# A change to a kernel

A Trainium2 kernel in raw Bass. Each change is traced through the code before it is run; then its result is given, and at the end why.

## The inputs

From the reference program:

~~~python
D_MODEL = 1024
BATCH = 1
SEQ = 512
DEPTH = 1
N_META = 16
HEAD_DIM = 64
SWA_Q_HEADS = D_MODEL // (2 * HEAD_DIM)
SWA_KV_HEADS = max(SWA_Q_HEADS // 4, 1)
SWA_GROUP = SWA_Q_HEADS // SWA_KV_HEADS
FOX_HEADS = D_MODEL // (2 * HEAD_DIM)
SWA_Q_W = SWA_Q_HEADS * HEAD_DIM
SWA_KV_W = SWA_KV_HEADS * HEAD_DIM
FOX_W = FOX_HEADS * HEAD_DIM
D_MIX = SWA_Q_W + FOX_W
OFF_QA = SWA_Q_W
OFF_KA = OFF_QA + SWA_KV_W
OFF_VA = OFF_KA + SWA_KV_W
OFF_QB = OFF_VA + FOX_W
OFF_KB = OFF_QB + FOX_W
OFF_VB = OFF_KB + FOX_W
D_PROJ = OFF_VB + FOX_HEADS
WINDOW = 128
BLOCK = 128
N_BUCKETS = 32
MAX_DISTANCE = 128
D_FF = -(-8 * D_MODEL // (3 * 256)) * 256
EPS = 1e-6
NEG_INF = -1e30
DEPTH_2 = 2
CONF_WIDTH = 512
CONF_KERNEL = 31
SC_WIDTH = 512
SC_KERNEL = 3
MLA_HEADS = 8
QK_NOPE = 64
QK_ROPE = 32
V_HEAD = 64
Q_LORA = 384
KV_LORA = 256
MLA_WIDTH = MLA_HEADS * V_HEAD
ROPE_THETA = 10000.0
Q_BLOCK = 128
N_BRANCH = 3
LN_EPS = 1e-5
RMS_EPS = 1e-6
ADA_SCALE = 0.5
def setup_inputs(seed=0):
    out = dict(first_inputs(seed))
    for name, value in second_inputs(seed + 1).items():
        if name != "x":
            out[name + "_2"] = value
    return out
def setup_inputs(seed=0):
    import zlib
    import numpy as np
    out = dict(_drawn_inputs(seed))
    spreads = {}
    factors = {'sinks': 8.0,
     'b_ada_2': 4.742,
     'conv_a_w_2': 3.335,
     'conv_a_b_2': 8.0,
     'ln_a_g_2': 8.0,
     'ln_a_b_2': 8.0,
     'w_a_out_2': 3.112,
     'q_norm_g_2': 8.0,
     'kv_norm_g_2': 8.0,
     'w_uq_2': 8.0,
     'w_ukv_2': 5.327,
     'w_c_out_2': 5.282}
    for name, (base, spread) in spreads.items():
        noise = np.random.default_rng([zlib.crc32(name.encode()), seed]).standard_normal(out[name].shape)
        drawn = base * np.exp(spread * noise) if base else spread * noise
        out[name] = __import__('jax').numpy.asarray(drawn.astype(out[name].dtype))
    for name, factor in factors.items():
        out[name] = (out[name] * factor).astype(out[name].dtype)
    return out
~~~

## The kernel

This version passes the check below. Parts that the changes do not touch are left out, as marked.

~~~python
import math
from contextlib import ExitStack
import numpy as np
import concourse.bass as bass
from concourse import mybir
ALU = mybir.AluOpType
ACT = mybir.ActivationFunctionType
AX = mybir.AxisListType
F32 = mybir.dt.float32
F32R = mybir.dt.float32r
I32 = mybir.dt.int32
P = 128
T = 512
NM = 16
D = 1024
KD = D // P
DH = 64
HEADS = 8
FF = 2816
KF = FF // P
NB = T // P
# ... lines 22 to 39 left out
ROW_W, ROW_M = 384, 272
# ... lines 41 to 43 left out
V_LAG, V_LAB = V_CAB + KC, V_CAB + 2 * KC
# ... lines 45 to 54 left out
    def add(self, k=1):
# ... lines 56 to 64 left out
class Chain:
    def __init__(self, eng, sem, base=0):
        self.eng, self.sem, self.base, self.n = eng, sem, base, 0
# ... lines 68 to 73 left out
    def link(self, ins):
        self.need(self.mark(ins))
# ... lines 76 to 80 left out
SPREADS1 = 4
SQUARES2 = 5 + KC + KD + 2
# ... lines 83 to 95 stand in the diff
    n1 = KD * (Q2_TILES + QA_TILES)
    if i < n1:
        t = i // KD
        return t, i % KD, KD, S_Q2 + t // 2, t % 2
    t = (i - n1) // 4
    return Q2_TILES + QA_TILES + t, (i - n1) % 4, 4, S_OF + t // 4, t % 4
def tiles_ended(j):
# ... lines 103 to 129 stand in the diff
        base = (nc.sbuf_base + 31) // 32 * 32
        at = [base]
        def sb_at(name, shape, dt, offset):
            assert offset + 4 * int(np.prod(shape[1:])) <= nc.sbuf_usable_end // 32 * 32, name
            return nc.alloc_sbuf_tensor_at(name, shape, dt, offset=offset)
        def sb(name, shape, dt=F32, offset=None):
            if offset is not None:
                at[0] = offset
            t = sb_at(name, shape, dt, at[0])
            at[0] += (4 * int(np.prod(shape[1:])) + 31) // 32 * 32
            return t
        def sem(name):
            return ctx.enter_context(nc.semaphore(name))
        h = sb("h", [P, KD, T])
        o_xh = at[0]
        Xh1 = sb("Xh1", [P, KD, NM + T], F32R)
        Xh = sb_at("Xh", [P, KD, T], F32R, o_xh)
        o_xl = at[0]
        Xl1 = sb("Xl1", [P, KD, NM + T], F32R)
        Xf1 = sb_at("Xf1", [P, KD, NM + T], F32, o_xl)
        Xl = sb_at("Xl", [P, KD, T], F32R, o_xl)
        Xf = sb_at("Xf", [P, KD, T], F32, o_xl)
        o_wlo = at[0]
        w_raw = sb("w_raw", [P, NBUF, SLOT])
        w_lo = sb_at("w_lo", [P, NBUF, SLOT], F32R, o_wlo)
        o_whi = at[0]
        w_hi = sb("w_hi", [P, NBUF, SLOT], F32R)
        ident = sb("ident", [P, P])
        ones = sb("ones", [P, P])
        mask = sb("mask", [P, NM + 384 + P])
# ... lines 160 to 164 left out
        pos = sb_at("pos", [P, T], I32, at[0])
        rope_q = sb("rope_q", [P, T])
        o_sq = at[0]
        sq = sb("sq", [P, 2, T])
        acc = sb("acc", [P, T])
        R = sb("R", [P, T])
        tmp = sb("tmp", [P, 2, T])
# ... lines 172 to 178 stand in the diff
        warm = sb("warm", [P, 1])
# ... lines 180 to 186 stand in the diff
        def in_phase(offset):
            return offset + (o_whi - offset) % 256
        R0 = at[0] = in_phase(at[0])
        o_qb = at[0]
        Qb = sb("Qb", [P, HEADS, T])
        Qa = sb("Qa", [P, 4, T])
# ... lines 193 to 199 stand in the diff
        o_fox = [in_phase(o_kb + 8 * (NM + T) * i) for i in range(4)]
        assert all(o + 8 * T <= o_kb + 8 * (NM + T) * (i + 1) for i, o in enumerate(o_fox))
        fox_h = [sb_at(f"fox_h{i}", [P, T], F32R, o_fox[i]) for i in range(4)]
        fox_l = [sb_at(f"fox_l{i}", [P, T], F32R, o_fox[i] + 4 * T) for i in range(4)]
# ... lines 204 to 211 stand in the diff
        PTm = sb("PTm", [P, 2, 2 * P], offset=o_p + 15040)
        o_end = at[0]
        brow = sb_at("brow", [P, HEADS, ROW], F32, o_qb)
        assert 4 * HEADS * ROW <= 4 * (HEADS + 4) * T
        tabb_hi = sb("tabb_hi", [33, HEADS, P], F32R, offset=o_p)
        o_hot = at[0]
        onehot = sb("onehot", [33, ROW])
        onehot_r = sb_at("onehot_r", [33, ROW], F32R, o_hot)
        tabb_lo = sb("tabb_lo", [33, HEADS, P], F32R)
        assert at[0] <= o_end
# ... lines 222 to 227 left out
        wf_hi = sb("wf_hi", [P, KD, 8], F32R)
        wf_lo = sb("wf_lo", [P, KD, 8], F32R)
# ... lines 230 to 236 stand in the diff
        y = sb("y", [P, KD, T])
        act_h = sb("act_h", [P, 4, T], F32R)
# ... lines 239 to 241 left out
        sgate = sb_at("sgate", [P, 2, T], F32, R0 + KF * 4 * T + 4 * D)
        ada_prod = sb("ada_prod", [P, D], offset=R0 + KF * 4 * T)
        Q = sb("Q", [P, HEADS, T], offset=R0)
        K = sb("K", [P, HEADS, T])
        Vc = sb("Vc", [P, NB, T])
        o_pc = at[0]
        Pc = sb("Pc", [P, tri(NB) * P])
        PTc = [sb("PTc0", [P, tri(NB) * P]), sb_at("PTc1", [P, tri(NB) * P], F32, o_sq + 4 * T)]
        o_yc = at[0]
        yc_h = sb("yc_h", [P, KC, T], F32R)
        yc_l = sb("yc_l", [P, KC, T], F32R)
        o_cg = at[0]
        cg = sb("cg", [P, KC, T])
        o_ain = at[0]
# ... lines 256 to 263 left out
        assert at[0] <= o_cg
        cacc = sb("cacc", [P, KC, T], offset=R0)
        o_bx = at[0]
        bx = sb("bx", [P, KC, CB - 1 + T])
        o_yb = at[0] = in_phase(at[0])
        yb_h = sb("yb_h", [P, KC, T], F32R)
        yb_l = sb("yb_l", [P, KC, T], F32R)
        o_m = at[0]
        btmp = sb("btmp", [P, 4, T])
        assert at[0] <= o_yc
        m = sb("m", [P, KD, T], offset=o_m)
        assert at[0] <= o_yc
# ... lines 276 to 282 left out
        ps = ctx.enter_context(nc.psum_tensor("ps", [P, 8 * T], F32))
        def bank(b, n=T, p0=0, p1=P, c0=0):
            return ps[p0:p1, b * T + c0:b * T + c0 + n]
        def vec(L, c):
            return vec2[:, bass.ds(L, 1), c]
        B_O, B_ST = 6, 7
# ... lines 289 to 302 left out
        bank_read = [sem("bank_read0"), sem("bank_read1")]
# ... lines 304 to 331 left out
        f_log = sem("f_log")
        ls_done = sem("ls_done")
# ... lines 334 to 347 stand in the diff
        brow_out = sem("brow_out")
        bias_in = sem("bias_in")
        s_full = sem("s_full")
        max_done = sem("max_done")
        exp_done = sem("exp_done")
        p_done = sem("p_done")
        t_full = sem("t_full")
        pt_done = sem("pt_done")
        pv_done = sem("pv_done")
        o_hi = sem("o_hi")
        o_lo = sem("o_lo")
# ... lines 359 to 388 left out
        scratch = nc.dram_tensor("bias_scratch", (HEADS, P * ROW + ROW), F32, kind="Internal").ap()
# ... lines 390 to 392 left out
        def _(sp):
# ... lines 394 to 406 left out
            sp.wait_ge(out_done, 128)
        @block.gpsimd
# ... lines 409 to 415 stand in the diff
            pool.wait_ge(x_in[3], 16)
            for dst, src in ((mask, "mask"), (vec2, "vec2"), (ropec, "ropec"), (cum_tri, "cum_tri")):
                view = dst[:, :, :] if len(dst.shape) == 3 else dst[:, :]
                pool.dma_start(view, a[src]).then_inc(consts_in, 16)
            pool.dma_start(bfb[:, :], a["b_forget"].partition_broadcast(P)).then_inc(consts_in, 16)
            pool.dma_start(sinkb[:, :], a["sinks"].partition_broadcast(P)).then_inc(consts_in, 16)
            pool.dma_start(pos[:, :], a["positions"].partition_broadcast(P)).then_inc(pos_in, 16)
            def add_up(n, norm, tiles):
# ... lines 424 to 426 left out
                (first, s0, c0), (second, s1, c1) = tiles[:2]
                pool.wait_ge(s0, c0)
                pool.wait_ge(s1, c1)
                nc.gpsimd.tensor_tensor(acc[:, :], first, second, ALU.add).then_inc(sq_added, 2)
                for j, (src, ready, count) in enumerate(tiles[2:]):
# ... lines 432 to 434 left out
            def squares(k0, n, ready):
                return [(sq[:, (k0 + j) % 2, :], sq_ready, ready + (j + 1)) for j in range(n)]
            for i in range(2):
                heads = slice(HEADS // 2 * i, HEADS // 2 * (i + 1))
                pool.wait_ge(brow_done, heads.stop)
                pool.dma_start(scratch[heads, 0:P * ROW].rearrange("h (p r) -> p h r", r=ROW), brow[:, heads, :]
                               ).then_inc(brow_out, 16)
            pool.wait_ge(brow_out, 32)
            nc.gpsimd.memset(Qb[DH:P, :, :], 0.0).then_inc(rows_zero, 1)
# ... lines 444 to 453 stand in the diff
            pool.dma_start(Qb[65:66, :, :], ncum[:, NM:NM + T]).then_inc(aug_in, 16)
            pool.wait_ge(slot_done, S_OW + 1)
# ... lines 456 to 463 left out
            for L in range(LAYERS):
# ... lines 465 to 472 left out
                nc.gpsimd.tensor_copy(K[DH:P, :, :], krope[DH:P, 0:1, :].to_broadcast([DH, HEADS, T])
# ... lines 474 to 484 left out
        def _(pe):
# ... lines 486 to 548 left out
            HALF = (NM + T) // 2
# ... lines 550 to 568 left out
            nc.tensor.matmul(bank(B_O, NM), ones[:, :], accm[:, :], start=True, stop=True).then_inc(meta_full, 1)
# ... lines 570 to 596 left out
            nc.tensor.transpose(bank(5, P, 0, NM), va[:, 0:NM], ident[:, :]).then_inc(va_turned, 1)
# ... lines 598 to 609 left out
            for g in (3, 4):
                split_ready(g)
                for t in range(NB):
                    if g == 3 and t % 2 == 0:
                        pe.wait_ge(bank_read[t // 2], fills.f[t // 2].val())
                    for kk in range(4):
                        k = 4 * (g - 3) + kk
                        whi, wlo = w(g, kk * T, T)
                        c = slice(NM + t * P, NM + (t + 1) * P)
# ... lines 619 to 622 left out
                if g == 3:
                    pe.wait_ge(brow_done, HEADS)
                    fills.take(0)
                for kk in range(4):
                    k = 4 * (g - 3) + kk
                    whi, wlo = w(g, kk * T, T)
                    last = mm3(bank(4, T, 0, NM), Xh1[:, k, 0:NM], Xl1[:, k, 0:NM], whi, wlo, k == 0, k == KD - 1)
                last.then_inc(slot_done, 1)
                if g == 3:
                    pe.wait_ge(ls_done, 1)
                    nc.tensor.matmul(bank(B_O, NM, 0, 8), ls[0:NM, NB, :], cum_tri[0:NM, 0:NM], start=True, stop=True)
                    nc.tensor.matmul(bank(B_ST, T, 0, 8), ls[0:NM, NB, :], cum_tri[0:NM, NM:NM + T], start=True,
                                     stop=False)
                    for t in range(NB):
                        last = nc.tensor.matmul(bank(B_ST, T - P * t, 0, 8, c0=P * t), ls[:, t, :],
# ... lines 638 to 642 left out
                pair_tile(5, j, fills, None, Xh1[:, :, NM:NM + T], Xl1[:, :, NM:NM + T], 1 - j
                          ).then_inc(tile_full if j == 0 else slot_done, 1)
# ... lines 645 to 652 stand in the diff
                        last = nc.tensor.matmul(buffer(j, T, T), q, Kb[:, hd, NM:NM + T], start=True, stop=True)
# ... lines 654 to 669 stand in the diff
                    pe.wait_ge(pt_done, j - 1)
                if j == 4:
                    pe.wait_ge(bank_read[1], q1_fill)
                if j == FOX_BATCHES // 2:
                    for b in range(2):
                        pe.wait_ge(bank_read[b], q2_fills[b])
# ... lines 676 to 720 stand in the diff
            done = 0
            def dense(until):
                nonlocal done
                for i in range(done, until):
# ... lines 725 to 731 left out
                    else:
                        if tile == Q2_TILES + QA_TILES:
                            pe.wait_ge(o_lo, k + 1)
# ... lines 735 to 740 left out
            def window_step(k, tiles):
                pe.wait_ge(o_lo, 4 + k + 1)
                for j in tiles:
                    if k == 0 and j < 2:
                        wait_fill(fills, j)
                    whi, wlo = w(S_OW, k * T + j * P)
# ... lines 747 to 753 stand in the diff
            pe.wait_ge(bank_read[0], fills.f[0].val())
            q1_fill = fills.f[1].val()
            scores(0)
            scores(1)
# ... lines 758 to 763 stand in the diff
                if j == BATCHES - 1:
# ... lines 765 to 772 stand in the diff
                window_step(k, (2, 3))
# ... lines 774 to 784 left out
            def two_slots(g, ready, b0, norm=None):
                split_ready(g)
                for k in range(KD):
# ... lines 788 to 790 left out
                    for i in range(4):
                        if i == 2:
                            split_ready(g + 1, k // 2)
                        if norm is not None and k == KD - 1 and i == 3:
                            spread(norm + 1, B_O)
# ... lines 796 to 799 left out
            keep_busy(2, bank(B_O), T)
            token_sums(1, 2 * KD - 1, (KD - 1,), B_ST)
            keep_busy(1, bank(B_O), T)
            spread(2, 5)
            keep_busy(3, bank(B_O), T)
# ... lines 805 to 826 left out
            def down_slot(q):
# ... lines 828 to 834 left out
                if q < KF // 2 - 1:
                    for kk in range(2):
                        pe.wait_ge(al_done, 2 * q + kk + 1)
# ... lines 838 to 864 left out
            def half_sums(L, c):
                n0, n1 = (FILL1[b] + FILL2 * (L + 1) - 1 + c for b in range(2))
# ... lines 867 to 869 left out
                pe.wait_ge(bank_read[1], n1)
# ... lines 871 to 1056 left out
        def _(sc):
            def act_(o_, i_, f, **kw):
                return nc.scalar.activation(o_, i_, f, **kw)
# ... lines 1060 to 1072 left out
            def root(norm, e=0):
                sc.wait_ge(sum_full, norm + 1)
                act_(R[:, :], bank(B_ST), ACT.Sqrt, bias=eps[:, e:e + 1]).then_inc(rt_done, 1)
            def hi(dst, n, k, src=None):
                sc.wait_ge(t_ready, n + 1)
                act_(dst, tmp[:, k % 2, :] if src is None else src, ACT.Copy).then_inc(hi_done, 1)
# ... lines 1079 to 1090 left out
            def bias_row(hd):
                sc.wait_ge(brow_full, hd + 1)
                act_(brow[:, hd, 0:ROW_W], bank(4, ROW_W), ACT.Copy)
                act_(brow[:, hd, ROW_W:ROW], bank(5, ROW_M), ACT.Copy).then_inc(brow_done, 1)
            def token_root(norm, b):
                sc.wait_ge(sum_full, norm + 1)
                act_(rs[:, :], bank(b, NB), ACT.Sqrt, bias=eps[:, 0:1]).then_inc(rt_done, 1)
            sc.wait_ge(init_done, 1)
            act_(warm[:, :], eps[:, 0:1], ACT.Sqrt)
            for j in range(KD):
                sc.wait_ge(x_in[j // 2], 16)
                square(h[:, j, :], j, j)
                if j == 1:
                    sc.wait_ge(meta_in, 32)
                    act_(sqm[:, :, :], metaT[:, :, :], ACT.Square, scale=D ** -0.5).then_inc(meta_sq, 1)
                    act_(wf_hi[:, :, :], wf[:, :, :], ACT.Copy).then_inc(wf_ready, 1)
                if j == 5:
                    sc.wait_ge(meta_full, 1)
                    act_(Rm[:, :], bank(B_O, NM), ACT.Sqrt, bias=eps[:, 0:1]).then_inc(meta_rt, 1)
# ... lines 1110 to 1113 left out
            for j in range(KD):
                hi(Xh1[:, j, :], j, j, Xf1[:, j, :])
# ... lines 1116 to 1127 stand in the diff
            slot_hi(2)
            sc.wait_ge(logits_full, 1)
            act_(cum[:, 0:HALF], bank(B_O, HALF, 0, 8), ACT.Copy)
            act_(cum[:, HALF:2 * HALF], bank(B_ST, HALF, 0, 8), ACT.Copy).then_inc(logits_read, 1)
            def keys_read(s, j):
                full(tf, s, j == 1)
                for e in range(2):
                    hd = 4 * (s - 1) + 2 * j + e
                    for half in range(2):
                        last = act_(Kb[0:DH, hd, HALF * half:HALF * (half + 1)],
                                    bank(2 * j + half, HALF, DH * e, DH * (e + 1)), ACT.Copy)
# ... lines 1139 to 1145 left out
            act_(fa[:, :, :], fa[:, :, :], ACT.Exp, scale=-1.0).then_inc(act_own, 1)
            sc.wait_ge(act_own, 2)
            act_(fa[:, :, :], fa[:, :, :], ACT.Ln, bias=ones[:, 0:1]).then_inc(f_log, 1)
# ... lines 1149 to 1164 left out
            act_(Vm[0:NM, P:P + T], bank(4, T, 0, NM), ACT.Copy).then_inc(bank_read[0], 1)
            def queries_read(hd0, b):
                for e in range(2):
                    last = act_(Qb[0:DH, hd0 + e, :], bank(b, T, DH * e, DH * (e + 1)), ACT.Copy, scale=-0.125)
# ... lines 1169 to 1174 left out
                if j == 0:
                    slot_hi(7)
# ... lines 1177 to 1191 stand in the diff
                c = 2 * T * (1 + j % 2)
# ... lines 1193 to 1203 stand in the diff
            def dense_read(t):
                last = t % 2 == 1 if t < Q2_TILES + QA_TILES else (t - Q2_TILES - QA_TILES) % 4 == 3
# ... lines 1206 to 1209 left out
                elif t < Q2_TILES + QA_TILES:
                    act_(Qa[:, t - Q2_TILES, :], bank(t % 2), ACT.Copy, scale=-0.125).then_inc(bank_read[t % 2], 1)
                else:
                    act_(y1[:, t - Q2_TILES - QA_TILES, :], bank(t % 2), ACT.Copy).then_inc(bank_read[t % 2], 1)
            sc.wait_ge(aug_in, 32)
# ... lines 1215 to 1225 stand in the diff
                if j in SPLITS:
                    slot_hi(*SPLITS[j])
# ... lines 1228 to 1250 left out
            act_(R[:, :], bank(B_O), ACT.Copy).then_inc(r_copied, 1)
            sc.wait_ge(c_in, 16)
            act_(cact[:, :], cact[:, :], ACT.Silu).then_inc(cact_done, 1)
            def down_hi(q):
                if q >= 2:
                    sc.wait_ge(slot_done, q + (S_DOWN - 1))
                for kk in range(2):
                    act_(act_h[:, 2 * (q % 2) + kk, :], act[:, 2 * q + kk, :], ACT.Copy).then_inc(ah_done, 1)
# ... lines 1259 to 1287 left out
            for L in range(LAYERS):
# ... lines 1289 to 1296 left out
                if L == 0:
                    for j in range(KD):
                        sc.wait_ge(x_norm, j + 1)
                        act_(Xh[:, j, :], Xf[:, j, :], ACT.Copy).then_inc(x_hi, 1)
                next_hi(2)
                for k in range(5):
# ... lines 1303 to 1307 left out
                    act_(lat[:, k, :], bank(LAT_BANK[k]), ACT.Copy).then_inc(bank_read[k % 2], 1)
# ... lines 1309 to 1315 left out
                act_(krope[96:P, 0, :], krope[64:96, 0, :], ACT.Copy).then_inc(kpe_both, 1)
# ... lines 1317 to 1334 left out
                for t in range(NB):
                    full(tf, G + L_UKV, t == NB - 1)
                    act_(Vc[:, t, :], bank(VC_BANK[t]), ACT.Copy).then_inc(bank_read[t % 2], 1)
                U0 = NB * HEADS * L
                def a_tile(i, j):
# ... lines 1340 to 1342 left out
                    elif j == 0:
# ... lines 1344 to 1346 left out
                        act_(sig, bank(0), ACT.Sigmoid if i < 4 else ACT.Copy).then_inc(bank_read[0], 1)
                for hd in range(HEADS):
                    next_hi(L_A + hd + 1)
                    for b in range(NB):
                        n = P * (b + 1)
                        sc.wait_ge(max2_done, U0 + (NB * hd + b + 1))
                        act_(Pc[:, P * tri(b):P * tri(b) + n], bank(2 + b, n), ACT.Exp, scale=-1.0,
                             bias=nmax[:, b:b + 1], accum_out=rsum[:, b:b + 1]).then_inc(exp2_done, 1)
                    a_tile(hd, 0)
                    for b in range(NB):
                        sc.wait_ge(t2_full, U0 + (NB * hd + b + 1))
                        if b == 0 and hd and hd % 2 == 0:
                            sc.wait_ge(pv2_done, HEADS // 2 * L + hd // 2)
# ... lines 1360 to 1366 left out
                for s in range(2, 8):
# ... lines 1368 to 1370 left out
                    act_(btmp[:, s % 2, :], bank(0), ACT.Copy if s < 4 else ACT.Silu).then_inc(bank_read[0], 1)
# ... lines 1372 to 1374 left out
                def scale_h(j):
                    if L == 0:
                        act_(h[:, j, :], h[:, j, :], ACT.Copy, scale=DEEPNORM_ALPHA).then_inc(h_scaled, 1)
# ... lines 1378 to 1380 left out
                def gate_tile(s, dst, q0, j):
                    full(tf, G + s, j == 1)
                    act_(dst[:, q0 + j, :], bank(j), ACT.Sigmoid).then_inc(bank_read[j], 1)
# ... lines 1384 to 1396 left out
                for s in range(4):
# ... lines 1398 to 1405 left out
                    if s == 1:
# ... lines 1407 to 1409 left out
                        for t in range(KC):
                            sc.wait_ge(ln_mid, KC * L + (t + 1))
                            act_(cacc[:, t, :], cacc[:, t, :], ACT.Silu, scale=vec(L, V_LAG + t),
                                 bias=vec(L, V_LAB + t)).then_inc(ya_act, 1)
# ... lines 1414 to 1416 left out
                for s in range(2):
                    next_hi(L_M + 17 + s)
                    tf.add(3)
                    for j in range(4 * s, 4 * s + 4):
                        sc.wait_ge(t_ready, split0 + (KD + 17 + j + 1))
                        act_(Xh[:, j, :], m[:, j, :], ACT.Copy).then_inc(hi_done, 1)
# ... lines 1423 to 1436 left out
                def half_root(c):
                    sc.wait_ge(var_done, 2 * L + c + 1)
                    act_(rs[:, 2 * c:2 * c + 2], var[:, 2 * c:2 * c + 2], ACT.Sqrt, bias=eps[:, 1:2]).then_inc(rt_done, 1)
                def half_x(j, c):
# ... lines 1441 to 1445 left out
                    else:
                        sc.wait_ge(x_norm, KD + KD * c + j + 1)
                        for dst in (Xf, Xh):
                            last = act_(dst[:, j, cs], h[:, j, cs], ACT.Identity, scale=lnp[:, 0, j:j + 1],
                                        bias=lnp[:, 1, j:j + 1])
# ... lines 1451 to 1476 left out
        def _(ve):
            own = Chain(ve, dve_own)
            def tt(o_, a_, b_, op):
                return nc.vector.tensor_tensor(o_, a_, b_, op)
            def ts(o_, a_, s1, s2, op0, op1=None):
                return nc.vector.tensor_scalar(o_, a_, s1, s2, op0, op1) if op1 is not None else \
                    nc.vector.tensor_scalar(o_, a_, s1, s2, op0)
# ... lines 1484 to 1495 left out
            def split(items, n0, k0):
                for i, (pre, _, _) in enumerate(items):
                    if not (isinstance(n0, int) and n0 + i < 2):
                        ve.wait_ge(lo_done, n0 + (i - 1))
                    pre(tmp[:, (k0 + i) % 2, :]).then_inc(t_ready, 1)
# ... lines 1501 to 1544 left out
            own.link(nc.vector.reciprocal(Rm[:, :], Rm[:, :]))
# ... lines 1546 to 1560 left out
            own.link(ts(ntab[:, :], tab[:, :], -1.0, None, ALU.mult))
            nc.vector.tensor_copy(onehot_r[:, :], onehot[:, :])
            for hd in range(HEADS):
                t = ts(tabb_hi[:, hd, :], ones[0:33, :], ntab[:, hd:hd + 1], None, ALU.mult)
            own.link(t)
            for hd in range(HEADS):
                last = stt(tabb_lo[:, hd, :], ones[0:33, :], ntab[:, hd:hd + 1], tabb_hi[:, hd, :],
# ... lines 1568 to 1578 stand in the diff
            for t in range(NB):
                last = tt(fx[:, t, :], bank(B_O, 8, c0=32 + 8 * t), bfb[:, :], ALU.add)
            last.then_inc(f_biased, 1)
            tt(fx[0:NM, NB, :], bank(B_O, 8, 0, NM, c0=32 + 8 * NB), bfb[0:NM, :], ALU.add).then_inc(f_biased, 1)
# ... lines 1583 to 1589 left out
            own.link(nc.vector.tensor_copy(R[:, :], pos[:, :]))
            own.link(ts(ang, R[:, :], ropec[:, 0:1], None, ALU.mult))
            own.link(ts(cnt, ang, 1.0 / (2 * math.pi), ropec[:, 1:2], ALU.mult, ALU.add))
            own.link(ts(cnt, cnt, ROUND, None, ALU.add))
            own.link(ts(cnt, cnt, -ROUND, None, ALU.add))
            for part in (TWO_PI_1, TWO_PI_2, TWO_PI_3):
                own.link(stt(ang, cnt, -part, ang, ALU.mult, ALU.add))
            own.link(ts(ang, ang, ropec[:, 2:3], 3.1415925, ALU.add, ALU.min))
            ts(ang, ang, -3.1415925, None, ALU.max).then_inc(ang_done, 1)
            ve.wait_ge(cum_full, 1)
            nc.vector.tensor_copy(cum[:, 0:NM], bank(B_O, NM, 0, 8))
            own.link(nc.vector.tensor_copy(cum[:, NM:NM + T], bank(B_ST, T, 0, 8)))
            ts(ncum[:, 0:NM], cum[:, 0:NM], -1.0, None, ALU.mult).then_inc(cum_done, 1)
            ts(ncum[:, NM:NM + T], cum[:, NM:NM + T], -1.0, None, ALU.mult).then_inc(cum_done, 1)
            ve.wait_ge(rows_zero, 1)
            nc.vector.memset(Qb[64:66, :, :], 1.0).then_inc(rows_out, 1)
            for t in range(NB):
                tf.add()
                ve.wait_ge(tile_full, 1 + 3 + t)
                nc.vector.tensor_copy(V[:, t, P:P + T], bank(t)).then_inc(v_read, 1)
            ve.wait_ge(rope_done, 1)
            own.link(ts(rope_q[:, :], rope_q[:, :], ropec[:, 3:4], None, ALU.mult))
            nc.vector.memset(rope_q[0:DH, :], 1.0).then_inc(ada_done, 1)
            slot_lo(6)
            slot_lo(7)
            def maxima(j):
# ... lines 1616 to 1641 stand in the diff
                        own.link(nc.vector.reciprocal(rinv[:, c], rsum[:, c]))
                    p = Pr[:, j % 2, r0:r0 + n]
                    last = ts(p, p, rinv[:, c], None, ALU.mult)
                last.then_inc(p_done, 1)
            def out_lo(i):
                ve.wait_ge(o_hi, i + 1)
                tt(ol[i], bank(B_O + i % 2), oh[i], ALU.subtract).then_inc(o_lo, 1)
            maxima(0)
            for j in range(BATCHES):
# ... lines 1651 to 1657 stand in the diff
                    slot_lo(*SPLITS[j - 1])
                if j % 4 == 1 and j > 4:
# ... lines 1660 to 1716 left out
            def down_lo(q):
                for kk in range(2):
                    ve.wait_ge(ah_done, 2 * q + kk + 1)
                    r = 2 * (q % 2) + kk
                    tt(act_l[:, r, :], act[:, 2 * q + kk, :], act_h[:, r, :], ALU.subtract).then_inc(al_done, 1)
# ... lines 1722 to 1775 left out
            for j in range(KD):
# ... lines 1777 to 1780 left out
                ts(Xf[:, j, :], h[:, j, :], ada[:, 8 + j:9 + j], ada[:, j:j + 1], ALU.mult, ALU.add).then_inc(x_norm, 1)
# ... lines 1782 to 1788 left out
            for L in range(LAYERS):
# ... lines 1790 to 1804 left out
                tt(krope[64:96, 1, :], bank(B_O, T, 96, P), rope_q[96:P, :], ALU.mult).then_inc(bank_read[1], 1)
# ... lines 1806 to 1809 left out
                ts(krope[64:96, 0, :], krope[64:96, 0, :], -MLA_SCALE, None, ALU.mult).then_inc(kpe_done, 1)
# ... lines 1811 to 1833 left out
                def max2(hd, b):
# ... lines 1835 to 1838 left out
                    nc.vector.tensor_tensor_reduce(bank(2 + b, n), bank(2 + b, n), mask[:, NM + 384 - P * b:NM + 384 + P],
                                                   1.0, 3e38, ALU.add, ALU.min, nmax[:, b:b + 1]).then_inc(max2_done, 1)
                def norm2(hd, b):
# ... lines 1842 to 1844 left out
                    ts(p, p, rinv[:, b:b + 1], None, ALU.mult).then_inc(p2_done, 1)
                def gate_c(i):
                    ve.wait_ge(pv2_done, HEADS // 2 * L + (i + 1))
# ... lines 1848 to 2106 left out
def _stream(x):
# ... lines 2108 to 2110 left out
    def pair(w, a, b):
# ... lines 2112 to 2122 left out
    heads = [np.concatenate([r(DH * i, DH), r(DH * (4 + i), DH)]) for i in range(4)]
    pair(w_in, qa + heads[0], qa + heads[1])
    pair(w_in, qa + heads[2], qa + heads[3])
    rows = np.concatenate([r(512, 512)] + heads)
    for r0 in (0, 512):
# ... lines 2128 to 2216 left out
~~~

## The check

Each version is built for the chip and then run in the instruction-level simulator with its race detector on. The run must end, and the outputs must be finite and agree with the reference within bounds. A version can fail by a data race, a semaphore race, a deadlock, NaN or inf, wrong values, a read of memory that it has not written, or a refusal by the build. The simulator fills memory that was never written with NaN and refuses most reads of bytes that still belong to an earlier tile.

## Change 1, to the kernel above

~~~diff
--- before.py
+++ after.py
@@ -83,13 +83,14 @@
 NORM1, NORM2 = 4, 7
 SP1, SP2 = 2 * KD, 5 + 3 * KC + KD
 HC = T // 2
-OWN1, OWN2 = 134, 199
+OWN1, OWN2 = 119, 199
 BATCHES = 2 * HEADS * 2
 FOX_BATCHES = BATCHES // 2
 S_Q2, S_QA, S_OF, S_OW = 6, 7, 9, 11
 Q2_TILES, QA_TILES, OF_TILES = 2, 4, 8
 DENSE_STEPS = KD * (Q2_TILES + QA_TILES) + 4 * OF_TILES
 FIRST_STEPS = 7
+KM = NM + 1
 def dense_until(j):
     return FIRST_STEPS + -(-(j + 1) * (DENSE_STEPS - FIRST_STEPS) // BATCHES)
 def dense_step(i):
@@ -103,27 +104,27 @@
     return [dense_step(i)[0] for i in range(dense_until(j - 1), dense_until(j))
             if dense_step(i)[1] == dense_step(i)[2] - 1]
 SPLITS = {j0 + k: (g, k) for j0, g in ((2, 8), (9, 9), (15, 10), (22, 11), (27, 12)) for k in range(4)}
-def batch_head(j):
+def fox_head(j):
     return 2 * (j // 4) + j % 2
-def batch_blocks(j):
-    first = j // 2 % 2 == 0
-    if j < FOX_BATCHES:
-        return (0, 3) if first else (1, 2)
-    return (0, 1) if first else (2, 3)
-def batch_keys(j, b):
-    return NM + P * (b + 1 if j < FOX_BATCHES else min(b, 1) + 1)
+def fox_blocks(j):
+    return (0, 3) if j // 2 % 2 == 0 else (1, 2)
+def local_batch(j):
+    return divmod(j - FOX_BATCHES, NB)
+def local_keys(b):
+    return P * (min(b, 1) + 1)
 def batch_columns(j):
-    first, second = batch_blocks(j)
-    n1, n2 = batch_keys(j, first), batch_keys(j, second)
-    c2 = T - NM if j < FOX_BATCHES and second == 3 else T
-    return ((first, n1, 0, 0), (second, n2, c2, n1))
+    if j >= FOX_BATCHES:
+        n = KM + local_keys(local_batch(j)[1])
+        return ((n, 0, 0), (n, T, n))
+    n1, n2 = (NM + P * (b + 1) for b in fox_blocks(j))
+    return ((n1, 0, 0), (n2, T - NM if n2 == NM + T else T, n1))
 def batch_turned(j):
-    first, second = batch_blocks(j)
     if j >= FOX_BATCHES:
-        return ((0, 0), (1, 0), (1, 1)) if second == 1 else ((2, 1), (2, 2), (3, 2), (3, 3))
-    if second == 3:
-        return ((0, 0), (3, 0), (3, 1), (3, 2), (3, 3))
-    return ((1, 0), (2, 0), (1, 1), (2, 1), (2, 2))
+        n = local_keys(local_batch(j)[1]) // P
+        return tuple((e, k) for e in range(2) for k in range(n))
+    if fox_blocks(j)[1] == 3:
+        return ((0, 0), (1, 0), (1, 1), (1, 2), (1, 3))
+    return ((0, 0), (1, 0), (0, 1), (1, 1), (1, 2))
 def program(nc, a, out):
     ctx = ExitStack()
     with ctx:
@@ -172,7 +173,6 @@
         nmax = sb("nmax", [P, 4])
         rsum = sb("rsum", [P, 4])
         rinv = sb("rinv", [P, 4])
-        esink = sb("esink", [P, 4])
         ada_sum = sb("ada_sum", [P, 2])
         rs = sb("rs", [P, NB])
         ri = sb("ri", [P, NB])
@@ -180,7 +180,6 @@
         lnp = sb("lnp", [P, 4, KD])
         bfb = sb("bfb", [P, 8])
         sinkb = sb("sinkb", [P, 8])
-        nsink = sb("nsink", [P, 8])
         tab = sb("tab", [33, 8])
         ntab = sb("ntab", [33, 8])
         delta, var = rsum, rinv
@@ -193,7 +192,7 @@
         o_kb = at[0]
         Kb = sb("Kb", [P, HEADS, NM + T])
         o_ka = at[0]
-        at[0] += 4 * (NM + T)
+        at[0] += (4 * (KM + T) + 31) // 32 * 32
         V = sb("V", [P, NB, 640])
         Vm = sb("Vm", [P, 640])
         y1 = sb_at("y1", [P, KD, T], F32, o_qb)
@@ -204,8 +203,8 @@
         oh = [t[:, :] for t in fox_h] + [Xh[:, 4 + i, :] for i in range(4)]
         ol = [t[:, :] for t in fox_l] + [Xl[:, 4 + i, :] for i in range(4)]
         o_b0 = at[0]
-        bias0 = sb("bias0", [P, HEADS, NM + P])
-        bias1 = sb("bias1", [P, HEADS, NM + 2 * P])
+        bias0 = sb("bias0", [P, HEADS, KM + P])
+        bias1 = sb("bias1", [P, HEADS, KM + 2 * P])
         o_p = at[0]
         Pr = sb("Pr", [P, 2, 2 * NM + 5 * P])
         PT = sb("PT", [P, 2, 5 * P])
@@ -230,7 +229,7 @@
         fx = sb("fx", [P, NB + 1, 8])
         fa = sb("fa", [P, NB + 1, 8])
         ls = sb("ls", [P, NB + 1, 8])
-        Ka = [sb_at("Ka0", [P, NM + T], F32, o_ka), sb("Ka1", [P, NM + T])]
+        Ka = sb_at("Ka", [P, KM + T], F32, o_ka)
         cum = sb("cum", [8, NM + T], offset=o_p + 10816)
         ncum = sb("ncum", [8, NM + T], offset=o_p + 10816 + 2112)
         act = sb("act", [P, KF, T], offset=R0)
@@ -334,14 +333,12 @@
         cum_full = sem("cum_full")
         cum_done = sem("cum_done")
         aug_in = sem("aug_in")
-        nsink_done = sem("nsink_done")
         va_copied = sem("va_copied")
         va_turned = sem("va_turned")
         v_read = sem("v_read")
         rows_out = sem("rows_out")
         pads_zero = sem("pads_zero")
         rows_zero = sem("rows_zero")
-        sink_done = sem("sink_done")
         tabb_done = sem("tabb_done")
         brow_full = sem("brow_full")
         brow_done = sem("brow_done")
@@ -409,7 +406,7 @@
         def _(pool):
             pool.dma_start(ident[:, :], a["ident"]).then_inc(first_in, 16)
             pool.dma_start(vec1[:, :], a["vec1"]).then_inc(first_in, 16)
-            for i, pad in enumerate((Vm[:, :], PTm[:, :, :], Ka[0][DH:P, :], Ka[1][0:DH, :], Kb[DH:P, :, :])):
+            for i, pad in enumerate((Vm[:, :], PTm[:, :, :], Ka[:, 0:1], Kb[DH:P, :, :])):
                 if i:
                     pool.wait_ge(pads_zero, i)
                 nc.gpsimd.memset(pad, 0.0).then_inc(pads_zero, 1)
@@ -444,10 +441,10 @@
             def skew(dst, c0, n):
                 src = scratch[:, c0:c0 + P * (ROW - 1)].rearrange("h (p r) -> p h r", r=ROW - 1)[:, :, 0:n]
                 pool.dma_start(dst, src).then_inc(bias_in, 16)
-            skew(bias0[:, :, 0:NM], ROW_W + P - 1 + P, NM)
-            skew(bias0[:, :, NM:NM + P], P - 1 + P, P)
-            skew(bias1[:, :, 0:NM], ROW_W + P - 1, NM)
-            skew(bias1[:, :, NM:NM + 2 * P], P - 1, 2 * P)
+            skew(bias0[:, :, 1:KM], ROW_W + P - 1 + P, NM)
+            skew(bias0[:, :, KM:KM + P], P - 1 + P, P)
+            skew(bias1[:, :, 1:KM], ROW_W + P - 1, NM)
+            skew(bias1[:, :, KM:KM + 2 * P], P - 1, 2 * P)
             pool.wait_ge(cum_done, 2)
             pool.wait_ge(rows_out, 1)
             pool.dma_start(Kb[64:65, :, :], cum[:, :]).then_inc(aug_in, 16)
@@ -645,8 +642,8 @@
             def buffer(j, c0, n, p1=P):
                 return ps[0:p1, 2 * T * (1 + j % 2) + c0:2 * T * (1 + j % 2) + c0 + n]
             def fox_scores(j):
-                hd = batch_head(j)
-                for b, n, c0, _ in batch_columns(j):
+                hd = fox_head(j)
+                for b, (n, c0, _) in zip(fox_blocks(j), batch_columns(j)):
                     q = Qb[:, hd, b * P:(b + 1) * P]
                     if b == 3:
                         nc.tensor.matmul(buffer(j, c0, NM), q, Kb[:, hd, 0:NM], start=True, stop=True)
@@ -654,16 +651,17 @@
                     else:
                         last = nc.tensor.matmul(buffer(j, c0, n), q, Kb[:, hd, 0:n], start=True, stop=True)
                 return last
-            def swa_scores(j):
-                i, kv = (j - FOX_BATCHES) // 4, j % 2
-                for b, n, c0, _ in batch_columns(j):
-                    q = Qa[:, i, b * P:(b + 1) * P]
-                    if b < 2:
-                        last = nc.tensor.matmul(buffer(j, c0, n), q, Ka[kv][:, 0:n], start=True, stop=True)
-                    else:
-                        nc.tensor.matmul(buffer(j, c0, NM), q, Ka[kv][:, 0:NM], start=True, stop=True)
-                        last = nc.tensor.matmul(buffer(j, c0 + NM, 2 * P), q,
-                                                Ka[kv][:, NM + P * (b - 1):NM + P * (b + 1)], start=True, stop=True)
+            def local_scores(j):
+                i, b = local_batch(j)
+                n = KM + local_keys(b)
+                pieces = [slice(0, n)] if b < 2 else [slice(0, KM), slice(KM + P * (b - 1), KM + P * (b + 1))]
+                c0 = 0
+                for keys in pieces:
+                    for e in range(2):
+                        rows = slice(DH * e, DH * (e + 1))
+                        last = nc.tensor.matmul(buffer(j, T * e + c0, keys.stop - keys.start),
+                                                Qa[rows, i, b * P:(b + 1) * P], Ka[rows, keys], start=True, stop=True)
+                    c0 += keys.stop - keys.start
                 return last
             def scores(j):
                 if j >= 2:
@@ -676,45 +674,59 @@
                 if j >= FOX_BATCHES and j % 4 == 0:
                     i = (j - FOX_BATCHES) // 4
                     pe.wait_ge(bank_read[i % 2], qa_fills[i])
-                (fox_scores if j < FOX_BATCHES else swa_scores)(j).then_inc(s_full, 1)
+                (fox_scores if j < FOX_BATCHES else local_scores)(j).then_inc(s_full, 1)
             def transposes(j):
                 pe.wait_ge(p_done, j + 1)
                 units = batch_columns(j)
-                for i, (_, _, _, r0) in enumerate(units):
-                    nc.tensor.transpose(buffer(j, P * i, P, NM), Pr[:, j % 2, r0:r0 + NM], ident[:, :])
-                r0_of = {b: r0 for b, _, _, r0 in units}
-                for m_, (b, k) in enumerate(batch_turned(j)):
-                    kk = k if j < FOX_BATCHES else k - max(b - 1, 0)
-                    c = r0_of[b] + NM + P * kk
+                m0 = 0 if j < FOX_BATCHES else 1
+                for i, (_, _, r0) in enumerate(units):
+                    nc.tensor.transpose(buffer(j, P * i, P, NM), Pr[:, j % 2, r0 + m0:r0 + m0 + NM], ident[:, :])
+                for m_, (i, k) in enumerate(batch_turned(j)):
+                    c = units[i][2] + m0 + NM + P * k
                     last = nc.tensor.transpose(buffer(j, 2 * P + P * m_, P), Pr[:, j % 2, c:c + P], ident[:, :])
                 last.then_inc(t_full, 1)
-            def values(j):
+            def head_out(j, e):
+                return bank(B_O + j // 4 % 2, T, DH * e, DH * (e + 1)).rearrange("p (b q) -> p b q", b=NB)
+            def fox_values(j):
                 if j % 4 == 1 and j >= 8:
                     pe.wait_ge(o_lo, j // 4 - 1)
                 pe.wait_ge(pt_done, j + 1)
-                first, second = batch_blocks(j)
+                first, second = fox_blocks(j)
                 turned = batch_turned(j)
                 def pair(x):
                     return x.rearrange("p (b q) -> p b q", b=2)
                 heads = []
                 for e in range(2):
-                    hd = batch_head(j - 1 + e)
-                    cols = slice(P + DH * hd, P + DH * (hd + 1)) if hd < HEADS else slice(DH * e, DH * (e + 1))
-                    head = bank(B_O + j // 4 % 2, T, DH * e, DH * (e + 1)).rearrange("p (b q) -> p b q", b=NB)
-                    both = head[:, first:second + 1:second - first, :]
-                    heads.append((cols, head, both))
+                    hd = fox_head(j - 1 + e)
+                    head = head_out(j, e)
+                    heads.append((slice(P + DH * hd, P + DH * (hd + 1)), head, head[:, first:second + 1:second - first, :]))
                 for e, (cols, head, both) in enumerate(heads):
                     nc.tensor.matmul(both, Vm[:, cols], pair(PTm[:, e, :]), start=True, stop=False)
                 m_ = 0
                 while m_ < len(turned):
-                    b, k = turned[m_]
+                    i, k = turned[m_]
                     n = 2 if m_ + 1 < len(turned) and turned[m_ + 1][1] == k else 1
                     c = slice(P * m_, P * (m_ + n))
                     m_ += n
                     for e, (cols, head, both) in enumerate(heads):
-                        last = nc.tensor.matmul(both if n == 2 else head[:, b, :], V[:, k, cols],
+                        last = nc.tensor.matmul(both if n == 2 else head[:, (first, second)[i], :], V[:, k, cols],
                                                 pair(PT[:, e, c]) if n == 2 else PT[:, e, c],
                                                 start=False, stop=m_ == len(turned))
+                last.then_inc(pv_done, 1)
+            def local_values(j):
+                _, b = local_batch(j)
+                if b == 0:
+                    pe.wait_ge(o_lo, j // 4 - 1)
+                pe.wait_ge(pt_done, j + 1)
+                n = local_keys(b) // P
+                for e in range(2):
+                    nc.tensor.matmul(head_out(j, e)[:, b, :], Vm[:, DH * e:DH * (e + 1)], PTm[:, j % 2, P * e:P * (e + 1)],
+                                     start=True, stop=False)
+                for k in range(n):
+                    for e in range(2):
+                        c = P * (n * e + k)
+                        last = nc.tensor.matmul(head_out(j, e)[:, b, :], V[:, max(b - 1, 0) + k, DH * e:DH * (e + 1)],
+                                                PT[:, j % 2, c:c + P], start=False, stop=k == n - 1)
                 last.then_inc(pv_done, 1)
             q2_fills = [fills.f[b].val(1) for b in range(2)]
             qa_fills = [fills.f[i % 2].val(2 + i // 2) for i in range(QA_TILES)]
@@ -747,7 +759,7 @@
                     last = mm3(bank(j), whi, wlo, oh[4 + k], ol[4 + k], k == 0, k == 3)
                     if k == 3:
                         last.then_inc(slot_done if j == 3 else tile_full, 1)
-            pe.wait_ge(pads_zero, 5)
+            pe.wait_ge(pads_zero, 4)
             pe.wait_ge(cum_done, 2)
             pe.wait_ge(aug_in, 32)
             pe.wait_ge(v_read, 1 + NB)
@@ -758,6 +770,8 @@
             dense(dense_until(-1))
             for j in range(BATCHES):
                 transposes(j)
+                if j > FOX_BATCHES:
+                    local_values(j - 1)
                 dense(dense_until(j))
                 if j + 2 < BATCHES:
                     scores(j + 2)
@@ -765,8 +779,9 @@
                     split_ready(S_OW)
                     window_step(0, (0, 1))
                     window_step(1, (0, 1))
-                if j % 2:
-                    values(j)
+                if j < FOX_BATCHES and j % 2:
+                    fox_values(j)
+            local_values(BATCHES - 1)
             assert done == DENSE_STEPS
             window_step(2, (0, 1))
             for k in range(3):
@@ -1116,12 +1131,9 @@
             slot_hi(1)
             HALF = (NM + T) // 2
             full(tf, 0, False)
-            sc.wait_ge(pads_zero, 5)
-            for kv in range(2):
-                r = slice(DH * kv, DH * (kv + 1))
-                act_(Ka[kv][r, 0:HALF], bank(0, HALF, DH * kv, DH * (kv + 1)), ACT.Copy)
-                last = act_(Ka[kv][r, HALF:2 * HALF], bank(1, HALF, DH * kv, DH * (kv + 1)), ACT.Copy)
-            last.then_inc(bank_read[0], 1)
+            sc.wait_ge(pads_zero, 4)
+            act_(Ka[:, 1:1 + HALF], bank(0, HALF), ACT.Copy)
+            act_(Ka[:, 1 + HALF:1 + 2 * HALF], bank(1, HALF), ACT.Copy).then_inc(bank_read[0], 1)
             full(tf, 0, True)
             act_(va[:, 0:HALF], bank(2, HALF), ACT.Copy).then_inc(bank_read[1], 1)
             act_(va[:, HALF:2 * HALF], bank(3, HALF), ACT.Copy).then_inc(va_copied, 1)
@@ -1177,15 +1189,10 @@
             def exps(j):
                 k0 = 2 * (j % 2)
                 base = 2 * T * (1 + j % 2)
-                sc.wait_ge(max_done, j + 1)
                 if j >= 2:
                     sc.wait_ge(t_full, j - 1)
-                if j >= FOX_BATCHES:
-                    i = batch_head(j) - HEADS
-                    hs = i // 2 + 4 * (i % 2)
-                    act_(esink[:, k0:k0 + 2], nmax[:, k0:k0 + 2], ACT.Exp, bias=sinkb[:, hs:hs + 1]
-                         ).then_inc(sink_done, 1)
-                for i, (_, n, c0, r0) in enumerate(batch_columns(j)):
+                for i, (n, c0, r0) in enumerate(batch_columns(j)):
+                    sc.wait_ge(max_done, 2 * j + i + 1)
                     act_(Pr[:, j % 2, r0:r0 + n], ps[:, base + c0:base + c0 + n], ACT.Exp, scale=-1.0,
                          bias=nmax[:, k0 + i:k0 + i + 1], accum_out=rsum[:, k0 + i:k0 + i + 1]).then_inc(exp_done, 1)
             def turned_copy(j):
@@ -1193,11 +1200,11 @@
                 n = P * len(batch_turned(j))
                 sc.wait_ge(t_full, j + 1)
                 if j >= 2:
-                    sc.wait_ge(pv_done, j // 2)
+                    sc.wait_ge(pv_done, j // 2 if j < FOX_BATCHES + 2 else j - FOX_BATCHES // 2 - 1)
                 act_(PT[:, j % 2, 0:n], ps[:, c + 2 * P:c + 2 * P + n], ACT.Copy)
                 act_(PTm[0:NM, j % 2, :], ps[0:NM, c:c + 2 * P], ACT.Copy).then_inc(pt_done, 1)
             def out_hi(i):
-                sc.wait_ge(pv_done, 2 * (i + 1))
+                sc.wait_ge(pv_done, 2 * (i + 1) if i < 4 else 4 * (i - 1))
                 if i == 4:
                     sc.wait_ge(slot_done, S_OF)
                 act_(oh[i], bank(B_O + i % 2), ACT.Copy).then_inc(o_hi, 1)
@@ -1215,11 +1222,12 @@
             act_(warm[:, :], eps[:, 0:1], ACT.Exp)
             exps(0)
             for j in range(BATCHES):
-                if j % 2:
+                copy_first = j < FOX_BATCHES and j % 2
+                if copy_first:
                     turned_copy(j)
                 if j + 1 < BATCHES:
                     exps(j + 1)
-                if j % 2 == 0:
+                if not copy_first:
                     turned_copy(j)
                 for t in tiles_ended(j):
                     dense_read(t)
@@ -1568,11 +1576,10 @@
                            ALU.mult, ALU.subtract)
             last.then_inc(tabb_done, 1)
             ve.wait_ge(va_turned, 1)
-            ve.wait_ge(pads_zero, 5)
+            ve.wait_ge(pads_zero, 4)
             nc.vector.tensor_copy(V[:, :, 0:P], bank(4).rearrange("p (k q) -> p k q", k=NB))
             nc.vector.tensor_copy(Vm[0:NM, 0:P], bank(5, P, 0, NM)).then_inc(v_read, 1)
             ve.wait_ge(consts_in, 16 * N_CONST)
-            ts(nsink[:, :], sinkb[:, :], -1.0, None, ALU.mult).then_inc(nsink_done, 1)
             slot_lo(2)
             nc.vector.memset(Kb[64:66, :, :], 1.0)
             ve.wait_ge(f_full, 1)
@@ -1616,26 +1623,23 @@
                 k0 = 2 * (j % 2)
                 base = 2 * T * (1 + j % 2)
                 ve.wait_ge(s_full, j + 1)
-                for i, (b, n, c0, _) in enumerate(batch_columns(j)):
+                for i, (n, c0, _) in enumerate(batch_columns(j)):
                     if j < FOX_BATCHES:
-                        add, first = mask[:, 384 - P * b:384 - P * b + n], 3e38
+                        b = fox_blocks(j)[i]
+                        add = mask[:, 384 - P * b:384 - P * b + n]
                     else:
-                        hd = batch_head(j) - HEADS
-                        hs = hd // 2 + 4 * (hd % 2)
-                        add, first = (bias1 if b else bias0)[:, hs, :], nsink[:, hs:hs + 1]
+                        pair, b = local_batch(j)
+                        add = (bias1 if b else bias0)[:, pair + 4 * i, :]
                     s = ps[:, base + c0:base + c0 + n]
-                    last = nc.vector.tensor_tensor_reduce(s, s, add, 1.0, first, ALU.add, ALU.min,
-                                                          nmax[:, k0 + i:k0 + i + 1])
-                last.then_inc(max_done, 1)
+                    nc.vector.tensor_tensor_reduce(s, s, add, 1.0, 3e38, ALU.add, ALU.min,
+                                                   nmax[:, k0 + i:k0 + i + 1]).then_inc(max_done, 1)
             def normed(j):
                 k0 = 2 * (j % 2)
                 k = slice(k0, k0 + 2)
                 if j >= FOX_BATCHES:
                     ve.wait_ge(exp_done, 2 * j + 2)
-                    ve.wait_ge(sink_done, j - FOX_BATCHES + 1)
-                    own.link(tt(rsum[:, k], rsum[:, k], esink[:, k], ALU.add))
                     own.link(nc.vector.reciprocal(rinv[:, k], rsum[:, k]))
-                for i, (_, n, _, r0) in enumerate(batch_columns(j)):
+                for i, (n, _, r0) in enumerate(batch_columns(j)):
                     c = slice(k0 + i, k0 + i + 1)
                     if j < FOX_BATCHES:
                         ve.wait_ge(exp_done, 2 * j + i + 1)
@@ -1651,7 +1655,9 @@
                 normed(j)
                 if j + 1 == FOX_BATCHES:
                     ve.wait_ge(bias_in, 64)
-                    ve.wait_ge(nsink_done, 1)
+                    for dst in (bias0, bias1):
+                        last = ts(dst[:, :, 0], sinkb[:, :], -1.0, None, ALU.mult)
+                    own.link(last)
                 if j + 1 < BATCHES:
                     maxima(j + 1)
                 if j - 1 in SPLITS:
~~~

### Trace

1. The diff, hunk by hunk.
   - Constants: `OWN1` goes from 134 to 119, and `KM = 17` is new.
   - Batch helpers: the last 16 batches become (pair i, block b) with two heads each. Fox batches keep their blocks.
   - SBUF: `esink`, `nsink` and `Ka1` go. `Ka` is one [P, 529] tensor, and `bias0`/`bias1` gain a column.
   - Semaphores: `nsink_done` and `sink_done` go, and `pads_zero` ends at 4.
   - GpSimd: the pads become Vm, PTm, Ka column 0 and Kb. The skew DMAs start at column 1.
   - TensorE: `local_scores`, `local_values`, the transposes and the loop order change.
   - ScalarE: the Ka copies, `exps`, the `turned_copy` and `out_hi` counts, and the copy order change.
   - VectorE: `max_done` rises once per unit, the sink is written into bias column 0, and `normed` loses an add.

2. OWN1. Each of 16 local batches drops the link on `tt(rsum..., esink...)`, which is 16 fewer. `own.link(last)` after the sink writes adds one. 134 - 16 + 1 = 119, which matches.

3. Sizes. A Ka row is 529*4 = 2116 bytes, rounded to 2144. bias0 grows 4608 to 4640 and bias1 8704 to 8736. That is +96 bytes, against the removed Ka1. Growth is small, and the lines that place Ka1's old neighbours are left out. A local unit has at most n = 17+256 = 273 columns. Two take 546 of Pr's 672, and each fits its 512-column bank.

4. Is Ka complete before use? GpSimd zeroes `Ka[:, 0:1]`, and ScalarE waits `pads_zero, 4` (four pads). It then writes columns 1..264 and 265..528. Banks 0 and 1 carry kv 0 on partitions 0-63 and kv 1 on 64-127, as before. TensorE waits on `pads_zero, 4` and on later ScalarE increments of `bank_read`. All 529 columns have a writer.

5. Sink. The score column is q times zero, so 0, plus `bias[:, head, 0] = -sink`. The head index `pair + 4 * i` matches the old `hs`. With min and `scale=-1.0` the exponent is sink + nmax, and `accum_out` includes it, so the separate add is not needed. VectorE writes the column after `bias_in, 64` and links before `maxima(16)`. The earlier `consts_in` wait on VectorE covers `sinkb`.

6. Local matmuls. e=0 uses rows 0-63 and e=1 uses rows 64-127, at `T * e`, so bank 2 or 3 (4 or 5 for odd j). Do two row tiles meet in one bank? No: each bank sees only its own e. For b=2 the pieces are keys 0..16 at c0=0 and 145..400 at c0=17, both disjoint and each a complete product. In `local_values` the two heads share a bank on partition halves, hence different quadrants. Each group's start clears bits only, and earlier blocks in that bank are already finished.

7. Layout. For b=1, `batch_turned` gives (0,0),(0,1),(1,0),(1,1). PT column P*(n*e+k) with n=2 agrees. The transposes skip the sink by `m0 = 1`. Keys `max(b-1,0)+k` select V blocks 1,2 for b=2. Fox's unit index i maps back with `(first, second)[i]`.

8. `pv_done` counts. Fox gives 8 by j=15. `turned_copy(16)` and (17) wait 8. `turned_copy(18)` waits 18-8-1 = 9, which is local_values(16). `turned_copy(31)` waits 22, which is local_values(29). `out_hi(4)` waits 12, reached by local_values(19), and `out_hi(7)` waits 24, the last one. `local_values(16)` waits o_lo 3, so bank B_O's previous group 2 has been evacuated.

9. Could the order deadlock? At j=17 TensorE issues transposes(17), then local_values(16), needing pt_done 17 from turned_copy(16). That copy needs t_full 17 and pv_done 8, both earlier. turned_copy(18) needs local_values(16), issued before transposes(18). exps(j+1) needs t_full j, also earlier. At the tail, local_values(31) waits pt_done 32, which depends on transposes(31) only. No cycle shows in the printed lines.

10. Finer `max_done`. VectorE now increments after each unit, and ScalarE waits `max_done, 2 * j + i + 1`. Are the two units of a batch in separate banks? For local batches, yes: 0 and T. For fox blocks (1,2): n1 = 272 at 0 and n2 = 400 at T, also separate. For fox blocks (0,3): n1 = 144 at 0, but n2 = 16+512 = 528 = NM+T, so `T - NM if n2 == NM + T` puts unit 1 at column 496. It covers 496..1023: the last 16 columns of the first bank and all of the second.

11. Run j=0, where blocks are (0,3) and the base is 1024, bank 2. VectorE reduces unit 0 (bank 2, columns 0..143) and raises max_done to 1. It goes straight on to unit 1, reading and writing bank 2 columns 496..511 and bank 3. ScalarE's `exps(0)` has no t_full wait, meets max_done 1 and reads bank 2 columns 0..143, on the same 128 partitions. No wait orders this ACTIVATE against VectorE's second reduction.

12. Does anything close it? The old code raised max_done only on `last`, so both reductions finished before any exp. `exps` now has only the t_full wait, which concerns transposes of j-2. `exp_done` is waited on in `normed`, after maxima. The bytes are disjoint, so values in an address-only view stay right. But the Trainium skill's PSUM page says two engines on one bank and quadrant collide even at disjoint columns, with reads corrupted and writes mostly dropped, and that guarding must go by bank and quadrant rather than address. The same pair recurs at j=1, 4, 5, 8, 9, 12 and 13.

13. Other reuse. rsum and Pr of slot j%2 are rewritten after t_full j-1, which implies p_done j-1, so normed(j-2) is done. nmax of that slot is rewritten in maxima(j) after normed(j-1), past exp_done of j-2. These hold.

14. Weighing. Layout, counts, sink arithmetic and slots are closed by steps 2 to 9 and 13. The one open pair is ScalarE's first exp against VectorE's second reduction in bank 2 (bank 4 for odd j), from the very first fox batch. It is unordered on every schedule, though its bytes are disjoint, so the outcome hangs on the bank rule being enforced. The forecast is a PSUM bank conflict at j=0.

Verdict before the run: it fails with a data race (chance of passing: 39 in 100).

### Result

The version failed with a data race.

~~~text
PsumBankConflict: PSUM bank conflict (core 0): Activation READ(ps) and the earlier DVE WRITE(ps) both use PSUM bank 2, partitions 0-31, and nothing orders them: the earlier instruction is DVE instruction #105 and engine Activation is only synchronized with DVE instructions through #104.
Prior Instruction I-11647 : DVE TENSOR_TENSOR_REDUCE_ADD_MIN out=[dt.float32@ps_set+1520:[[4096, 128], [1, 528]], dt.float32@nmax_73_set+1:[[4, 128], [1, 1]]] in=[dt.float32@ps_set+1520:[[4096, 128], [1, 528]], dt.float32@mask_61_set:[[528, 128], [1, 528]], 300000000000000000000000000000000000000, 1] isa_opcode=174 verify=True op_name=TENSOR_TENSOR_REDUCE_ADD_MIN rd1_en=True subdim=0 shape=CustomDveShape.TTSS imm2=0.0 row=1 perf_max=0 stateful=False 
Current Instruction I-9630 : ACT Activation wait:S[max_done]>=1 out=[dt.float32@Pr_101_set:[[1344, 128], [1, 144]], dt.float32@rsum_74_set:[[4, 128], [1, 1]]] in=[dt.float32@ps_set+1024:[[4096, 128], [1, 144]], dt.float32@nmax_73_set:[[4, 128], [1, 1]], -1, 0] func=ActivationFunctionType.Exp  update:S[exp_done]++1
~~~

## Trying a fix

Steps 10 to 12 found this fault: the message's `max_done` >= 1 is unit 0's wait in `exps(0)`, and DVE instruction #105, 528 columns from 1520, is unit 1's reduction. ScalarE has to wait for both reductions wherever unit 1 starts below column `T`.

~~~diff
--- before.py
+++ after.py
@@ -1193,5 +1193,5 @@
                     sc.wait_ge(t_full, j - 1)
                 for i, (n, c0, r0) in enumerate(batch_columns(j)):
-                    sc.wait_ge(max_done, 2 * j + i + 1)
+                    sc.wait_ge(max_done, 2 * j + (2 if batch_columns(j)[1][1] < T else i + 1))
                     act_(Pr[:, j % 2, r0:r0 + n], ps[:, base + c0:base + c0 + n], ACT.Exp, scale=-1.0,
                          bias=nmax[:, k0 + i:k0 + i + 1], accum_out=rsum[:, k0 + i:k0 + i + 1]).then_inc(exp_done, 1)
~~~

For blocks (0,3) unit 1 starts at 496, so the first exp now waits for `2 * j + 2`, after both reductions; every other batch keeps its units in separate banks and its finer wait. `maxima(j)` does not wait on `exps(j)`, so no cycle arises, and no increment or `own` count moves. The remaining risk is a fault that the first one hid: the shifted SBUF offsets, or a count of `pv_done` in a left-out line. Chance of passing: 85 in 100.

The patched version passed the check.

The run confirms that no conflict of banks is left on the schedule that was run, and neither of the forecast's feared faults showed. The patch cures the fault: it raises the wait of unit 0 only in the eight batches with blocks (0, 3), where `batch_columns(j)[1][1]` is 496. Whether a chip agrees was not run.

## Why change 1 failed

The deciding rule is the one on the Trainium skill's PSUM page: two engines must be kept apart by bank and quadrant rather than by address, and the simulator's check enforces it. Before the change, `last.then_inc(max_done, 1)` came after both reductions and kept the first exp behind them.

A chip is exposed too: that page measures a ScalarE read against a VectorE write at disjoint columns as `PSUM_COLLISION`, with wrong data read. Whether these two would meet in the same cycle was not run.

The trace in hindsight. The forecast was right. Steps 10 and 11 decided it; the message names that very pair.

Step 12 overstates the damage with "writes mostly dropped". The page adds that a write colliding only with a read landed intact, and ScalarE's access to this bank is a read, so the wrong data are to be expected in the reads. Its words that `exps` "now has only the t_full wait" are also too narrow: the wait for `max_done` is still there, but for unit 0 it asks for `2 * j + 1`, one reduction short.

Step 3 left the space around the old `Ka1` open, and step 4 leans on fill counts whose lines are left out. The patched version changes one wait and nothing else, so its pass speaks for both in the simulator, as well as for the count `OWN1`, the sink column and the `pv_done` arithmetic. The trace named no second fault, and none showed.

Step 9's "depends on transposes(31) only" is too narrow: `turned_copy(31)` also waits for `pv_done` 22, as step 8 says, and `local_values(29)`, issued before transposes(31), supplies it, so no cycle follows.

To carry over. When one semaphore increment per batch is split into one per unit, check for each unit which PSUM banks the units still outstanding touch. A unit that begins in the previous unit's bank and quadrants must be ordered against another engine's read of that bank, by finishing before the read or by waiting for it, even at disjoint columns.
